# A change to a kernel

A Trainium2 kernel in raw Bass. Each change is traced through the code before it is run; then its result is given, and at the end why.

## The inputs

From the reference program:

~~~python
D_MODEL = 1024
BATCH = 1
SEQ = 128
DEPTH = 2
DEC_BATCH = 1
DEC_SEQ = 512
PAST_LEN = 128
GRID_W = 64
ATTN_WIDTH = 512
N_HEADS = 8
N_KV_HEADS = 2
HEAD_DIM = 64
GQA = N_HEADS // N_KV_HEADS
ROPE_THETA = 10000.0
ROT_PAIRS = HEAD_DIM // 4
Q_BLOCK = 128
SSM_WIDTH = 512
SSM_HEADS = 8
SSM_HEAD_DIM = 64
SSM_GROUPS = 2
SSM_STATE = 64
CONV_W = 5
CHUNK = 128
N_EXPERTS = 16
EC_FACTOR = 2
EXPERT_FF = 1024
EPS = 1e-6
MIX_WIDTH = ATTN_WIDTH + SSM_WIDTH
Q_DIM = N_HEADS * HEAD_DIM
KV_DIM = N_KV_HEADS * HEAD_DIM
BC_DIM = SSM_GROUPS * SSM_STATE
CONV_DIM = SSM_WIDTH + 2 * BC_DIM
IN_DIM = Q_DIM + 2 * KV_DIM + CONV_DIM + SSM_WIDTH + 2 * SSM_HEADS
SPLITS = (Q_DIM, Q_DIM + KV_DIM, Q_DIM + 2 * KV_DIM, Q_DIM + 2 * KV_DIM + CONV_DIM,
          Q_DIM + 2 * KV_DIM + CONV_DIM + SSM_WIDTH)
kernel_name = "hybrid_attn_ssd_ec_diffusion_step"
~~~

The reference program's inputs, by name, type and shape:

~~~text
x_prompt: float32 [1, 128, 1024]
x_sample: float32 [1, 512, 1024]
cache_k: float32 [1, 2, 128, 2, 64]
cache_v: float32 [1, 2, 128, 2, 64]
state_ssm: float32 [1, 2, 2, 8, 64, 64]
c: float32 [1, 1024]
c_ctx: float32 [1024]
norm1: float32 [2, 1024]
norm2: float32 [2, 1024]
ada_w: float32 [2, 1024, 6144]
ada_b: float32 [2, 6144]
w_in: float32 [2, 1024, 2064]
conv_w: float32 [2, 5, 768]
conv_b: float32 [2, 768]
q_norm: float32 [2, 64]
k_norm: float32 [2, 64]
A_log: float32 [2, 2, 8]
dt_bias: float32 [2, 2, 8]
d_skip: float32 [2, 8]
ssm_norm: float32 [2, 512]
w_out: float32 [2, 1024, 1024]
w_router: float32 [2, 1024, 16]
w_gate: float32 [2, 16, 1024, 1024]
w_up: float32 [2, 16, 1024, 1024]
w_down: float32 [2, 16, 1024, 1024]
~~~

## The kernel

This version passes the check below. Parts that the changes do not touch are left out, as marked.

~~~python
from contextlib import ExitStack
import numpy as np
import concourse.bass as bass
from concourse import mybir
F32 = mybir.dt.float32
F32R = mybir.dt.float32r
I32 = mybir.dt.int32
U32 = mybir.dt.uint32
ALU = mybir.AluOpType
ACT = mybir.ActivationFunctionType
AX = mybir.AxisListType
P = 128
D = 1024
KD = D // P
LAYERS = 2
CTX, LAT = 128, 512
TOK = CTX + LAT
NT = TOK // P
HD = 64
HEADS, KVH = 8, 2
GQ = HEADS // KVH
# ... lines 22 to 28 left out
EXP = 16
CAP_L, CAP_C = 64, 16
SLOT = CAP_L + CAP_C
GRP = 32
# ... lines 33 to 35 left out
PAD = 3 * GRP
MAIN = 768
REST = 256
# ... lines 39 to 45 left out
CL = CW + LAT
# ... lines 47 to 50 left out
def build(nc, x_prompt, x_sample, cache_k, cache_v, state, vrows, bparams, rope, ada_first, ada_rest, w_in, w_out,
          w_router, w_exp, x_res, new_k, new_v, new_h):
    ctx = ExitStack()
    with ctx:
# ... lines 55 to 58 left out
        RA = sb("RA", [P, NT * D])
        ident = sb("ident", [P, P])
# ... lines 61 to 94 left out
        idx_g = sb("idx_g", [SLOT, 1], I32)
# ... lines 96 to 106 left out
        RC = tb("RC", [P, NT * D])
# ... lines 108 to 111 left out
        xe = sb("xe", [P, KD, PAD])
        hdT = sb("hdT", [P, KD, PAD])
        ada1 = sb("ada1", [P, KD, 2 * D])
        PS = ctx.enter_context(nc.psum_tensor("PS", [P, 8 * 512], F32))
        def bank(b, n=512):
            return PS[:, b * 512:b * 512 + n]
        x_t = RA[:, :].rearrange("p (t d) -> p t d", t=NT)
# ... lines 119 to 129 left out
        g1b = RE[:, 0:2 * D].rearrange("p (s d) -> p s d", s=2)
        junk = RE[:, 2 * D:3 * D]
        optmp = RF[:, 0:D]
        halves = RA[:, :].rearrange("p (t c) -> p t c", t=NT)
# ... lines 134 to 138 left out
        qtmp = [a.rearrange("p (h d) -> p h d", h=HEADS) for a in (RA[:, 4096:4352], RA[:, 4352:4608], RE[:, 3200:3456], RE[:, 3456:3712])]
# ... lines 140 to 149 left out
        Gm = [halves[:, 2 + i, 0:512].rearrange("p (r g c) -> p r g c", r=2, g=2) for i in range(2)]
        xskip = arena[:, 5120:6144].rearrange("p (r c) -> p r c", r=2)
        ytmp2 = arena[:, W_Q:W_Q + 1024].rearrange("p (r c) -> p r c", r=2)
        xw = [arena[:, 4096 + 1024 * i:5120 + 1024 * i] for i in range(4)]
# ... lines 154 to 160 stand in the diff
        wb = RE[0:HROW + EXP, HALF:2 * HALF]
        topv = RE[0:HROW + EXP, 2 * HALF:2 * HALF + CAP_L]
        mrg = RE[0:EXP, 2 * HALF + CAP_L:2 * HALF + 4 * CAP_L].rearrange("p (i c) -> p i c", i=3)
        lgT = RF[:, 0:TOK]
        xs_early = [arena[:, t * D:(t + 1) * D] for t in range(4)] + [arena[:, W_Q:W_Q + D]]
        oneh = arena[0:SLOT, W_Q + D:W_Q + D + TOK]
        junk0 = arena[:, W_Q + 2 * D:W_Q + 3 * D]
        primes = []
        class Signal:
            def __init__(self, name, per, unit=1, primed=False):
                self.sem = ctx.enter_context(nc.semaphore(name))
                self.per, self.unit = per, unit
                self.one = int(primed)
                if primed:
                    primes.append(self.sem)
            def at(self, l, n):
                return l * (self.per * self.unit) + (n * self.unit + self.one)
        class Chain:
# ... lines 179 to 183 left out
            def link(self, ins):
                self.n += 1
                ins.then_inc(self.sem, 1)
# ... lines 187 to 193 left out
        vec_in = Signal("vec_in", 2, 16)
# ... lines 195 to 208 left out
        vec_ps = Signal("vec_ps", 1)
# ... lines 210 to 311 left out
        idx_rdy = Signal("idx_rdy", EXP + 2)
        idxs_rdy = Signal("idxs_rdy", EXP)
        held = Signal("held", 2 * EXP + 1, primed=True)
# ... lines 315 to 327 stand in the diff
        g2_rdy = Signal("g2_rdy", 1)
        TG_PS, TG_DVE, TG_ACT = (0, 10, 15), (0, 5, 8), (0, 5, 7)
        def unit(u):
# ... lines 331 to 335 left out
        xT_view = PS[:, 3072:4096].rearrange("p (b c) -> p b c", b=2)[:, :, 0:4 * SLOT].rearrange("p b (j s) -> p b j s", s=SLOT)
# ... lines 337 to 341 left out
        def place(n):
# ... lines 343 to 346 left out
        def _(sp):
# ... lines 348 to 370 left out
            for l in range(LAYERS):
# ... lines 372 to 381 left out
                if l:
                    sp.wait_ge(landed.sem, landed.at(l, 0) - 1)
                    sp.dma_start(arena[:, 0:4 * D].rearrange("p (t d) -> p t d", d=D), x_res[0:4 * P, :].rearrange("(t p) d -> p t d", p=P)
# ... lines 385 to 389 left out
                if l:
                    sp.wait_ge(dn_used.sem, dn_used.at(l, 0))
# ... lines 392 to 422 left out
                def down_parts(E):
                    for j in range(2):
                        sp.wait_ge(dn_used.sem, 2 * E + j)
# ... lines 426 to 475 left out
        def _(pe):
            mm = nc.tensor.matmul
            def vectors_turned(l):
                pe.wait_ge(vec_in.sem, vec_in.at(l, 2))
                nc.tensor.transpose(bank(0, VROWS), vr[0:VROWS, :], ident[0:VROWS, 0:VROWS]).then_inc(vec_ps.sem, 1)
            def first_modulation(l, chunks):
                for c in chunks:
                    if c % 2 == 0:
                        pe.wait_ge(ada_in[c // 2].sem, ada_in[c // 2].at(l, 1))
                    for q in range(4):
                        last = mm(PS[32 * q:32 * q + 2, 512:1024], silc[:, c, :], ada1[:, c, q * 512:(q + 1) * 512],
                                  start=(c == 0), stop=(c == KD - 1), skip_group_check=True)
                if c == KD - 1:
                    last.then_inc(ada_used.sem, 1)
            def first_rows(l):
# ... lines 491 to 493 left out
                for i in range(4):
                    last = nc.tensor.transpose(PS[:, 512 + i * P:512 + (i + 1) * P], mrows[:, i * P:(i + 1) * P], ident[:, :])
                last.then_inc(mod_ps.sem, 1)
            def last_rows_spread(l):
                pe.wait_ge(oh_rdy.sem, oh_rdy.at(l - 1, 1))
                for t in range(NT):
                    if t >= 3:
                        pe.wait_ge(x_add.sem, x_add.at(l - 1, t - 2))
                    for h in range(2):
                        o = last_rows(t) + 512 * h
                        last = mm(PS[:, o:o + 512], oneh[:, t * P:(t + 1) * P], ys[:, h * 512:(h + 1) * 512], start=True, stop=True)
# ... lines 505 to 507 left out
            def transpose_groups(l, groups):
                for g in groups:
# ... lines 510 to 512 left out
                    for i in range(4):
                        t, j = (0, 4 * g + i) if g < 2 else (1 + i, g - 2)
                        if i == 0 and g in (0, 2):
                            pe.wait_ge(xn_rdy.sem, xn_rdy.at(l, NT if g else 1))
                        src = xs_early[t] if l else x_t[:, t, :]
                        last = nc.tensor.transpose(bank(group_bank(l, g))[:, i * P:(i + 1) * P], src[:, j * P:(j + 1) * P], ident[:, :])
                    last.then_inc(tg_ps.sem, 1)
# ... lines 520 to 528 stand in the diff
                last.then_inc(xT_ps.sem, 1)
            def gate_up(l, e, E):
                pe.wait_ge(xe_rdy.sem, l * (EXP + 1) + (e + 1))
                for k in range(KD):
# ... lines 533 to 551 stand in the diff
                for k in range(KD):
                    if k % 4 == 0:
                        pe.wait_ge(ew_in[4 + k // 4].sem, E * 16 + 16)
                    w = down_weights(k)
                    flags = dict(stop=(k == KD - 1), skip_group_check=True)
                    first = k == 0
                    tok = lambda grp: hdT[:, k, GRP * grp:GRP * (grp + 1)]
                    for q in range(3):
                        mm(PS[GRP * q:GRP * (q + 1), 1536:2048], tok(q), w[:, 0:512], start=first, **flags)
                    for grp in range(2):
                        mm(PS[96:P, 1536 + grp * REST:1536 + (grp + 1) * REST], tok(grp), w[:, MAIN:D],
                           start=first and grp == 0, **flags)
                    for q in range(3):
                        mm(PS[GRP * q:GRP * (q + 1), 2048:2304], tok(q), w[:, 512:MAIN], start=first, **flags)
                    last = mm(PS[96:P, 2048:2304], tok(2), w[:, MAIN:D], start=first, **flags)
                    if k % 4 == 3:
                        last.then_inc(dn_used.sem, 1)
            pe.wait_ge(dve_consts, 4)
            pe.wait_ge(pool_consts, 5)
            for l in range(LAYERS):
# ... lines 572 to 583 left out
                def project(width, lhs, rhs, midway=None):
# ... lines 585 to 589 left out
                    o = place(n) * 512
                    for k in range(KD):
# ... lines 592 to 596 left out
                        last = mm(PS[:, o:o + width], lhs(k), rhs(k), start=(k == 0), stop=(k == KD - 1))
                    last.then_inc(ip_ps.sem, 1)
                    n += 1
                def rest_of_modulation(c):
                    pe.wait_ge(ada2_in[c % 2].sem, ada2_in[c % 2].at(l, c // 2 + 1))
                    for b in range(2):
                        for q in range(4):
                            last = mm(PS[32 * q:32 * q + 2, (6 + b) * 512:(7 + b) * 512], silc[:, c, :],
                                      ada2[:, c % 2, (4 * b + q) * 512:(4 * b + q + 1) * 512],
                                      start=(c == 0), stop=(c == KD - 1), skip_group_check=True)
                    last.then_inc(ada2_used.sem, 1)
                def conv_tokens(t):
# ... lines 609 to 612 left out
                    for c in range(5):
                        last = nc.tensor.transpose(PS[:, 2048 + c * P:2048 + (c + 1) * P], cv[:, c, conv_cols(t)], ident[:, :])
                    last.then_inc(tok_ps.sem, 1)
                def sums():
                    pe.wait_ge(ip_ev.sem, ip_ev.at(l, 17))
                    pe.wait_ge(a_rdy.sem, a_rdy.at(l, 1))
                    mm(PS[:, 1024:1064], upto[:, :], adt[:, :, 0:8], start=True, stop=True)
                    mm(PS[:, 1064:1104], since[:, :], adt[:, :, 8:16], start=True, stop=True)
                    mm(PS[:, 1104:1144], ones[:, :], adt[:, :, 0:8], start=True, stop=True)
                    mm(PS[:, 1144:1184], ones[:, :], adt[:, :, 8:16], start=True, stop=True).then_inc(cs_ps.sem, 1)
# ... lines 623 to 689 left out
                def within_chunk(t):
                    if t:
                        pe.wait_ge(yd_ev.sem, yd_ev.at(l, t))
                    for r in range(2):
                        pe.wait_ge(w_rdy.sem, w_rdy.at(l, 2 * t + r + 1))
                        pe.wait_ge(xdt_rdy.sem, xdt_rdy.at(l, 2 * t + r + 1))
                        for h in range(8):
                            last = mm(PS[:, 2048 + h * HD:2048 + (h + 1) * HD], EW[t % 2][:, r, h * P:(h + 1) * P],
                                      xdt[t % 2][:, r, h * HD:(h + 1) * HD], start=(r == 0 and h == 0), stop=(r == 1),
                                      skip_group_check=True)
# ... lines 700 to 781 left out
                def qk(u):
# ... lines 783 to 785 left out
                    if u == 0:
                        for m in range(GQ):
                            for g in range(KVH):
                                rows = slice(g * HD, (g + 1) * HD)
                                last = mm(PS[:, 3072 + g * 512 + m * P:3072 + g * 512 + (m + 1) * P], qT[rows, 0, m * P:(m + 1) * P], kT[rows, 0:P],
                                          start=True, stop=True)
                    else:
                        for o, n_, k0 in ((0, LAT, 2 * P), (LAT, P, P)):
                            for g in range(KVH):
                                rows = slice(g * HD, (g + 1) * HD)
# ... lines 796 to 859 left out
                for g in range(5):
# ... lines 861 to 865 left out
                    b = bank((4, 5, 6, 2, 3)[g])
                    for i in range(4):
                        t, j = (1 + i, 3 + g) if g else (0, 4 + i)
                        last = nc.tensor.transpose(b[:, i * P:(i + 1) * P], cat[:, t, j * P:(j + 1) * P], ident[:, :])
# ... lines 870 to 873 left out
                def normed_tile(t):
# ... lines 875 to 878 left out
                    for j in range(KD):
                        o = (4 + 2 * (t % 2)) * 512 + j * P
                        last = nc.tensor.transpose(PS[:, o:o + P], x_t[:, t, j * P:(j + 1) * P], ident[:, :])
                    last.then_inc(tg_ps.sem, 1)
                for t in range(NT):
# ... lines 884 to 888 left out
                    for hlf in range(2):
                        for k in range(KD):
                            o = (t % 2) * 1024 + hlf * 512
                            w = KD * IN_DIM + k * D + hlf * 512
                            last = mm(PS[:, o:o + 512], hT[:, k, t * P:(t + 1) * P], arena[:, w:w + 512],
# ... lines 894 to 898 left out
                def router(o, t0, t1):
                    pe.wait_ge(tg_dve.sem, tg_dve.at(l, TG_DVE[2] + t1))
                    pe.wait_ge(tg_act.sem, tg_act.at(l, TG_ACT[2] + t1))
                    for k in range(0, KD, 4):
                        for q in range(4):
                            last = mm(PS[32 * q:32 * q + EXP, o:o + (t1 - t0) * P], wr[:, k + q, :], hT[:, k + q, t0 * P:t1 * P],
                                      start=(k == 0), stop=(k + 4 == KD), skip_group_check=True)
                    return last
                def logits_turned(o, t0, t1):
                    for t in range(t0, t1):
                        last = nc.tensor.transpose(PS[:, o + (t - t0) * P:o + (t - t0 + 1) * P], lgT[:, t * P:(t + 1) * P], ident[:, :])
# ... lines 910 to 921 left out
                for t in range(NT):
                    last = nc.tensor.transpose(PS[0:EXP, t * P:(t + 1) * P], aff[:, t, :], ident[:, :])
                last.then_inc(affT_ps.sem, 1)
                for s in range(2):
                    for j in range(KD):
                        o = 2048 + (s * KD + j) * P
                        last = nc.tensor.transpose(PS[:, o:o + P], mod[:, 40 + j, s:s + 1].to_broadcast([P, P]), ident[:, :])
                last.then_inc(g2_ps.sem, 1)
                pe.wait_ge(top_rdy.sem, top_rdy.at(l, 1))
                for i in range(2):
                    last = nc.tensor.transpose(PS[0:SLOT, 1024 + i * P:1024 + (i + 1) * P], top[:, i, :], ident[:, :])
# ... lines 933 to 951 stand in the diff
                    first_modulation(l + 1, range(4))
                down(l * EXP + EXP - 1)
                if l + 1 < LAYERS:
# ... lines 955 to 957 left out
        def _(act):
# ... lines 959 to 963 left out
            def move_groups(l, amp, shift):
                for g in range(1, 10, 2):
                    act.wait_ge(tg_ps.sem, tg_ps.at(l, g + 1))
                    b = bank(group_bank(l, g))
# ... lines 968 to 973 left out
            def put(out, in_, a, s):
                if a is None:
                    return A(out, in_, ACT.Copy)
                if s is None:
                    return A(out, in_, ACT.Copy, scale=a)
                return A(out, in_, ACT.Identity, scale=a, bias=s)
            def shifted(l, t):
                act.wait_ge(tg_ps.sem, tg_ps.at(l, TG_PS[2] + t + 1))
                for j in range(4, KD):
                    o = (4 + 2 * (t % 2)) * 512 + j * P
                    last = put(hT[:, j, t * P:(t + 1) * P], PS[:, o:o + P], amp2[:, j, min(t, 1):min(t, 1) + 1],
                               mod[:, 24 + j, min(t, 1):min(t, 1) + 1])
# ... lines 986 to 1004 stand in the diff
                    act.dma_start(x_t[:, 1:NT, :], x_sample.rearrange("(t p) d -> p t d", p=P)).then_inc(x_in.sem, 16)
                act.wait_ge(vp_rdy.sem, vp_rdy.at(l, 1))
                if l == 0:
                    A(silc[:, :, :].rearrange("p k s -> p s k"), vp[:, R_C:R_C + 16].rearrange("p (s k) -> p s k", s=2),
                      ACT.Silu).then_inc(silc_rdy.sem, 1)
                def rows_copied():
                    act.wait_ge(ada_used.sem, ada_used.at(l, 1))
                    act.wait_ge(rows0.sem, rows0.at(l, 1))
                    for q in range(4) if l else (0, 1):
                        last = A(mrows[32 * q:32 * q + 2, :], PS[32 * q:32 * q + 2, 512:1024], ACT.Copy)
# ... lines 1015 to 1031 left out
                def evac(out, in_):
                    nonlocal n
                    act.wait_ge(ip_ps.sem, ip_ps.at(l, n + 1))
                    A(out, in_, ACT.Copy).then_inc(ip_ev.sem, 1)
                    n += 1
                def conv_silu(c):
                    act.wait_ge(conv_rdy.sem, conv_rdy.at(l, c + 1))
                    A(cv[:, c, :], cv[:, c, :], ACT.Silu).then_inc(xs_rdy.sem, 1)
                for c in range(NC_):
                    evac(xin[:, c, CW + 2:CW + 2 + LAT], bank(place(n)))
                    evac(xin[:, c, 2:2 + CTX], bank(place(n), CTX))
# ... lines 1043 to 1047 left out
                def keys_evac(t):
                    nonlocal n
                    b = bank(place(n))
                    act.wait_ge(ip_ps.sem, ip_ps.at(l, n + 1))
                    A(kv_t[:, t, :], b[:, 0:256], ACT.Copy)
                    A(dtr[:, t, :], b[:, 256:272], ACT.Copy).then_inc(ip_ev.sem, 1)
                    n += 1
                def queries_evac(t):
                    evac(q_t[:, t, :].rearrange("p (m g d) -> p g m d", m=GQ, g=KVH),
                         bank(place(n)).rearrange("p (g m d) -> p g m d", g=KVH, m=GQ))
                def tokens_evac(t):
                    act.wait_ge(tok_ps.sem, tok_ps.at(l, t + 1))
                    A(tokx[:, t, :], PS[:, 2048:2688], ACT.Copy).then_inc(tok_ev.sem, 1)
# ... lines 1061 to 1072 left out
                def queries_out(t):
                    act.wait_ge(qT_ps.sem, qT_ps.at(l, t + 1))
                    A(qT[:, t, 0:512], bank((5, 1, 2, 3, 1)[t]), ACT.Copy).then_inc(qT_rdy.sem, 1)
# ... lines 1076 to 1110 left out
                for t in range(NT):
                    if t == 0:
                        act.wait_ge(hf_ps.sem, hf_ps.at(l, 1))
                        act.wait_ge(h0_ps.sem, h0_ps.at(l, 1))
                        A(hst[:, :, :, :].rearrange("p r m c -> p (r m c)"), bank(6), ACT.Copy).then_inc(hf_ev.sem, 1)
# ... lines 1116 to 1122 left out
                    A(z_t[:, t, :], bank(place(n)), ACT.Silu).then_inc(ip_ev.sem, 1)
                    n += 1
                    if t == NT - 2:
                        act.wait_ge(kT_ps.sem, kT_ps.at(l, 1))
                        A(kT, PS[:, 1024:1792], ACT.Copy).then_inc(kT_rdy.sem, 1)
# ... lines 1128 to 1136 left out
                def unnormed(n):
# ... lines 1138 to 1140 left out
                    A(o_sb, bank(7), ACT.Copy).then_inc(o_cp.sem, 1)
# ... lines 1142 to 1165 left out
                A(g1b[:, 0, :], PS[:, 0:1024], ACT.Copy)
                A(g1b[:, 1, :], PS[:, 1024:2048], ACT.Copy).then_inc(g1_rdy.sem, 1)
                unnormed(GQ)
                for g in (1, 3):
                    act.wait_ge(tg_ps.sem, tg_ps.at(l, TG_PS[1] + g + 1))
                    A(hT[:, 3 + g, CTX:TOK], bank((4, 5, 6, 2, 3)[g]), ACT.Copy, scale=vp[:, R_SN + g - 1:R_SN + g]).then_inc(tg_act.sem, 1)
# ... lines 1172 to 1183 left out
                A(lgT[:, 0:3 * P], PS[:, 1024:1024 + 3 * P], ACT.Copy).then_inc(lg_cp.sem, 1)
                shifted(l, NT - 1)
                act.wait_ge(lg_ps.sem, lg_ps.at(l, 2))
                A(lgT[:, 3 * P:TOK], PS[:, 1536:1536 + 2 * P], ACT.Copy).then_inc(lg_cp.sem, 1)
# ... lines 1188 to 1190 left out
                act.wait_ge(stored.sem, stored.at(l, 2 * NT))
                A(g2r[0:CAP_L, :], PS[0:CAP_L, 3072:4096], ACT.Copy)
                for st in range(2):
# ... lines 1194 to 1204 stand in the diff
            chain = Chain(dve, "dve_chain", DVE_LINKS)
            first = Chain(dve, "dve_first", DVE_FIRST)
            loop = Chain(dve, "dve_loop", DVE_LOOP)
            link = chain.link
            def also(sig, ins, l, n):
                ins.then_inc(sig.sem, 1)
# ... lines 1211 to 1219 left out
            def move_groups(l, amp, shift):
                for g in range(0, 10, 2):
                    dve.wait_ge(tg_ps.sem, tg_ps.at(l, g + 1))
                    b = bank(group_bank(l, g))
# ... lines 1224 to 1234 left out
                return V.tensor_scalar(out, in_, a, s, ALU.mult, ALU.add)
            def column(ch, l, e, i, out, sig):
                ins = V.tensor_scalar(out, col[:, i, bass.ds(e, 1)] if not isinstance(e, int) else col[:, i, e:e + 1],
# ... lines 1238 to 1262 stand in the diff
                V.tensor_scalar(gcur[:, :].unsqueeze(2), gall[:, :, e:e + 1] if isinstance(e, int) else gall[:, :, bass.ds(e, 1)],
                                1.0, None, ALU.mult).then_inc(idxs_rdy.sem, 1)
                dve.wait_ge(idxs_rdy.sem, E + 1)
                dve.wait_ge(dn_used.sem, 2 * E + 3)
                V.scalar_tensor_tensor(ys[:, 0:MAIN], PS[0:SLOT, 1536:1536 + MAIN], gcur[0:SLOT, 0:1], g2r[:, 0:MAIN],
                                       ALU.mult, ALU.mult)
                for g, n in enumerate((GRP, GRP, CAP_C)):
                    o = 1536 + g * REST
                    ins = V.scalar_tensor_tensor(ys[GRP * g:GRP * g + n, MAIN:D], PS[PAD:PAD + n, o:o + REST], gcur[PAD:PAD + n, g:g + 1],
                                                 g2x[0:n, g // 2, :], ALU.mult, ALU.mult)
                ins.then_inc(ys_rdy.sem, 1)
            def vectors_in(l):
                dve.wait_ge(vec_ps.sem, vec_ps.at(l, 1))
                also(vp_rdy, V.tensor_copy(vp[:, :], bank(0, VROWS)), l, 1)
                V.memset(mrows, 0.0).then_inc(rows0.sem, 1)
            def last_slots(l):
                dve.wait_ge(iota_ps.sem, iota_ps.at(l, 1))
                for t in range(NT):
                    ins = V.tensor_scalar(oneh[:, t * P:(t + 1) * P], PS[0:SLOT, 1024:1024 + P], float(t * P - 1), col[:, 1, EXP - 1:EXP],
                                          ALU.add, ALU.is_equal)
                ins.then_inc(oh_rdy.sem, 1)
# ... lines 1284 to 1293 left out
            for l in range(LAYERS):
# ... lines 1295 to 1297 left out
                def rows_copied():
                    dve.wait_ge(ada_used.sem, ada_used.at(l, 1))
                    dve.wait_ge(rows0.sem, rows0.at(l, 1))
                    for q in (2, 3):
                        ins = V.tensor_copy(mrows[32 * q:32 * q + 2, :], PS[32 * q:32 * q + 2, 512:1024])
                    ins.then_inc(rows_dve.sem, 1)
                def modulation(b, place):
                    src = place.rearrange("p (i q c) -> p q i c", i=4, q=4)[:, :, :, 0:2]
                    return V.tensor_tensor(mod[:, 16 * b:16 * b + 16, :].rearrange("p (q i) s -> p q i s", q=4), src,
                                           vp[:, 16 * b:16 * b + 16].rearrange("p (q i) -> p q i", q=4).unsqueeze(3).broadcast_to([P, 4, 4, 2]), ALU.add)
                def first_rows():
# ... lines 1309 to 1311 left out
                    link(modulation(0, bank(1)))
# ... lines 1313 to 1318 left out
                def added(t):
                    dve.wait_ge(oh_ps.sem, oh_ps.at(l - 1, t + 1))
                    o = last_rows(t)
                    V.tensor_tensor(xs_early[t], PS[:, o:o + D], xs_early[t], ALU.add).then_inc(x_add.sem, 1)
                if l:
# ... lines 1324 to 1326 left out
                    mean_eps(l, 0, 0, D)
# ... lines 1328 to 1345 left out
                for c in range(NC_):
                    dve.wait_ge(tap0.sem, tap0.at(l, c + 1))
                    for w in range(1, CONV_W):
                        r_ = R_CW + w * NC_ + c
                        ins = V.scalar_tensor_tensor(cv[:, c, :], xin[:, c, w:w + CL], vp[:, r_:r_ + 1], cv[:, c, :], ALU.mult, ALU.add)
                        if w < CONV_W - 1:
                            link(ins)
                    ins.then_inc(conv_rdy.sem, 1)
# ... lines 1354 to 1375 left out
                for q in (2, 3):
                    ins = V.tensor_copy(mrows2[32 * q:32 * q + 2, :, :], PS[32 * q:32 * q + 2, 3072:4096].rearrange("p (b c) -> p b c", b=2))
                ins.then_inc(rows_dve2.sem, 1)
# ... lines 1379 to 1382 left out
                for h in range(KVH):
# ... lines 1384 to 1393 left out
                    ins = V.tensor_tensor(hi, ktmp[2], ktmp[3], ALU.add)
                    if h == KVH - 1:
                        ins.then_inc(k_rdy.sem, 1)
# ... lines 1397 to 1405 left out
                for g in range(2):
                    rows = slice(g * HD, (g + 1) * HD)
# ... lines 1408 to 1434 left out
                def masked(t):
                    dve.wait_ge(G_ps.sem, G_ps.at(l, 2 * t + 2))
                    for r in range(2):
                        G2 = bank(5, 256).rearrange("p (g c) -> p g c", g=2)
                        ins = V.tensor_tensor(Gm[t % 2][:, r, :, :], G2, (upto, since)[r][:, :].unsqueeze(1).broadcast_to([P, 2, P]), ALU.mult)
                    also(gm_rdy, ins, l, t + 1)
                def weights(t):
                    for r in range(2):
                        dve.wait_ge(e_rdy.sem, e_rdy.at(l, 2 * t + r + 1))
                        for g in range(2):
                            e_ = EW[t % 2][:, r, g * 512:(g + 1) * 512].rearrange("p (h i) -> p h i", h=GQ)
                            ins = V.tensor_tensor(e_, e_, Gm[t % 2][:, r, g, :].unsqueeze(1).broadcast_to([P, GQ, P]), ALU.mult)
                        ins.then_inc(w_rdy.sem, 1)
                masked(0)
                weights(0)
                for s in range(4):
                    dve.wait_ge(S_ps.sem, S_ps.at(l, s + 1))
                    if s == 0:
                        V.tensor_copy(hctx.rearrange("p r c -> p (r c)"), bank(4)).then_inc(h_rdy.sem, 1)
# ... lines 1454 to 1459 left out
                def tile_out(t):
                    y = cat[:, t, 512:1024]
                    dve.wait_ge(skip_rdy.sem, skip_rdy.at(l, t + 1))
                    if t:
                        dve.wait_ge(y_ps.sem, y_ps.at(l, t))
                        for r in range(2):
                            off = PS[:, 3072:4096].rearrange("p (g r c) -> p g r c", g=2, r=2)[:, :, r, :].rearrange("p g (h c) -> p g h c", c=HD)
                            ins = V.tensor_tensor(ytmp2[:, r, :].rearrange("p (g h c) -> p g h c", g=2, c=HD), off,
# ... lines 1468 to 1506 left out
                def attended(n):
# ... lines 1508 to 1510 left out
                    V.tensor_tensor(out, shape(bank(7)), shape(o_sb), ALU.mult).then_inc(o_ev.sem, 1)
                def maxima(u):
                    t, m = unit(u)
                    dve.wait_ge(s_ps.sem, s_ps.at(l, u + 1))
                    for g in range(KVH):
                        if u == 0:
                            ins = V.tensor_reduce(nmax[:, 0, :, g:g + 1], bank(6 + g).rearrange("p (m s) -> p m s", m=GQ),
                                                  AX.X, ALU.max, negate=True)
                        else:
                            ins = V.tensor_reduce(nmax[:, t, m, g:g + 1], PS[:, g * 1024:g * 1024 + LAT + P], AX.X, ALU.max, negate=True)
                        ins.then_inc(max_rdy.sem, 1)
# ... lines 1522 to 1539 left out
                for g in (0, 2, 4):
                    dve.wait_ge(tg_ps.sem, tg_ps.at(l, TG_PS[1] + g + 1))
                    b = bank((4, 5, 6, 2, 3)[g])
                    if g:
                        ins = V.tensor_scalar(hT[:, 3 + g, CTX:TOK], b, vp[:, R_SN + g - 1:R_SN + g], None, ALU.mult)
                    else:
                        for i in range(4):
                            ins = V.tensor_scalar(hT[:, 4 + i, 0:CTX], b[:, i * P:(i + 1) * P], vp[:, R_SN + i:R_SN + i + 1], None, ALU.mult)
                    ins.then_inc(tg_dve.sem, 1)
# ... lines 1549 to 1551 left out
                def shifted(t):
                    dve.wait_ge(tg_ps.sem, tg_ps.at(l, TG_PS[2] + t + 1))
                    st = min(t, 1)
                    for j in range(4):
                        o = (4 + 2 * (t % 2)) * 512 + j * P
                        ins = V.tensor_scalar(hT[:, j, t * P:(t + 1) * P], PS[:, o:o + P], amp2[:, j, st:st + 1], mod[:, 24 + j, st:st + 1],
                                              ALU.mult, ALU.add)
                    ins.then_inc(tg_dve.sem, 1)
# ... lines 1560 to 1563 left out
                for t in range(NT - 1):
                    dve.wait_ge(op_ps.sem, op_ps.at(l, t + 1))
                    also(x2_rdy, gated(t, slice(0, D), op_ev, t + 1), l, t + 1)
                    if t:
                        shifted(t - 1)
                    mean_eps(l, 2, t, D)
# ... lines 1570 to 1578 left out
                mean_eps(l, 2, NT - 1, D)
# ... lines 1580 to 1583 left out
                for i, (o, t0, t1) in enumerate(((3072, 0, 3), (3584, 3, 5))):
                    dve.wait_ge(lgt_ps.sem, lgt_ps.at(l, i + 1))
                    lg = PS[:, o:o + (t1 - t0) * P].rearrange("p (t q c) -> p t q c", t=t1 - t0, q=4)[:, :, :, 0:EXP].rearrange("p t q e -> p t e q")
                    ins = V.tensor_reduce(aff[:, t0:t1, :], lg, AX.X, ALU.add)
                link(ins)
# ... lines 1589 to 1601 left out
                for i in range(CAP_L // 8):
# ... lines 1603 to 1605 left out
                    if i + 1 < CAP_L // 8:
                        ins = V.match_replace(nxt, topv[:, o], cur, -1.0)
                        V.max_index(topu[:, o], topv[:, o], cur)
                        link(ins)
# ... lines 1610 to 1628 left out
                V.memset(xe[:, :, SLOT:PAD], 0.0)
                V.tensor_copy(gall[0:SLOT, 0, :], PS[0:SLOT, 1024:1024 + EXP])
                for g, n in enumerate((GRP, GRP, CAP_C)):
                    V.tensor_copy(gall[PAD:PAD + n, g, :], PS[GRP * g:GRP * g + n, 1024:1024 + EXP])
                also(col_rdy, V.tensor_copy(col[:, :, 0:EXP], PS[0:SLOT, 1024:1280].rearrange("p (i e) -> p i e", i=2)[:, :, 0:EXP]), l, 1)
# ... lines 1634 to 1651 stand in the diff
                    vectors_in(l + 1)
                    last_slots(l)
                rows_out(l, EXP - 1, l * EXP + EXP - 1)
        @block.gpsimd
        def _(pool):
# ... lines 1657 to 1662 left out
            G.memset(ident[:, :], 0.0).then_inc(pool_consts, 1)
            pool.wait_ge(pool_consts, 2)
            pool.wait_ge(dve_consts, 4)
            G.affine_select(out=ident[:, :], in_=ident[:, :], compare_op=ALU.not_equal, fill=1.0, base=0,
# ... lines 1667 to 1675 left out
            def gather():
                G.indirect_dma_start(out=xg, out_offset=None, in_=xn_dram[:, :],
                                     in_offset=bass.IndirectOffsetOnAxis(ap=idx_g[:, 0:1], axis=0),
                                     ).then_inc(gathered.sem, 16)
            def scatter(E, before):
                pool.wait_ge(ys_rdy.sem, E + 2)
                hold_here(before)
                G.indirect_dma_start(out=x_res[:, :], out_offset=bass.IndirectOffsetOnAxis(ap=idx_s[:, 0:1], axis=0),
# ... lines 1684 to 1688 left out
            for l in range(LAYERS):
# ... lines 1690 to 1742 left out
                pool.wait_ge(stored.sem, stored.at(l, 2 * NT))
                pool.wait_ge(tg_ps.sem, tg_ps.at(l, 20))
                pool.wait_ge(idx_rdy.sem, idx_rdy.at(l, 1))
# ... lines 1746 to 1752 stand in the diff
                next_gather(1, held.at(l, 1))
                next_gather(2, held.at(l, 2))
                with pool.Fori(1, EXP - 1) as e:
                    E = l * EXP + e
# ... lines 1757 to 1764 left out
                pool.wait_ge(gathered.sem, gathered.at(l, EXP + 1))
            land(LAYERS * EXP - 1)
DVE_LINKS, DVE_FIRST, DVE_LOOP = 101, 2, 1
def rope_table():
    t = np.arange(LAT)
    inv = (10000.0 ** (-np.arange(16, dtype=np.float32) / np.float32(16))).astype(np.float32)
    ang = np.concatenate([(t // GRID_W).astype(np.float32)[:, None] * inv,
                          (t % GRID_W).astype(np.float32)[:, None] * inv], axis=1)
    tab = np.zeros((TOK, 64), np.float32)
    tab[:, 0:32] = 1.0
    tab[CTX:, 0:32] = np.cos(ang)
    tab[CTX:, 32:64] = np.sin(ang)
    return np.ascontiguousarray(tab.reshape(NT, P, 64).transpose(1, 0, 2))
def by_pairs(w_out):
    heads = w_out[:, 0:HEADS * HD].reshape(LAYERS, KVH, GQ, HD, D).transpose(0, 2, 1, 3, 4).reshape(LAYERS, HEADS * HD, D)
    return np.concatenate([heads, w_out[:, HEADS * HD:]], axis=1)
def input_groups(w_in):
    by_rows = lambda w: w.reshape(LAYERS, KD, P, -1).transpose(0, 2, 1, 3).reshape(LAYERS, P, -1)
    chunks = [by_rows(w_in[..., 768 + c * P:768 + (c + 1) * P]) for c in range(NC_)]
    steps = np.concatenate([w_in[..., 512:768], w_in[..., 2048:2064]], axis=-1)
    return np.concatenate([by_rows(w_in[..., 1536:2048]), *chunks, by_rows(steps), by_rows(w_in[..., 0:512])], axis=-1)
def expert_slabs(w_gate, w_up, w_down):
# ... lines 1787 to 1794 stand in the diff
    from concourse.bass_utils import run_bass_kernel_spmd
    a = {k: np.asarray(v) for k, v in inputs.items()}
    L = LAYERS
    both = lambda v: np.broadcast_to(v.reshape(1, 8, P), (L, 8, P))
    arrays = {
        "x_prompt": a["x_prompt"].reshape(CTX, D),
        "x_sample": a["x_sample"].reshape(LAT, D),
        "cache_k": a["cache_k"].reshape(L, P, P),
        "cache_v": a["cache_v"].reshape(L, P, P),
        "state": a["state_ssm"].reshape(L, 2, HEADS, HD, HD),
        "vrows": np.concatenate([
            a["ada_b"].reshape(L, 48, P), a["norm1"].reshape(L, 8, P), a["norm2"].reshape(L, 8, P),
            a["ssm_norm"].reshape(L, 4, P), a["conv_b"].reshape(L, NC_, P),
            a["conv_w"].reshape(L, CONV_W * NC_, P), both(a["c_ctx"]), both(a["c"])], axis=1),
        "bparams": np.concatenate([
            a["q_norm"], a["k_norm"], a["A_log"].reshape(L, 16), a["dt_bias"].reshape(L, 16), a["d_skip"]], axis=1),
        "rope": rope_table(),
        "ada_first": a["ada_w"][..., 0:2 * D], "ada_rest": a["ada_w"][..., 2 * D:], "w_in": input_groups(a["w_in"]), "w_out": by_pairs(a["w_out"]), "w_router": a["w_router"],
        "w_exp": expert_slabs(a["w_gate"], a["w_up"], a["w_down"]),
    }
    arrays = {k: np.ascontiguousarray(v) for k, v in arrays.items()}
    outs = {"x_res": (TOK, D), "new_k": (L, P, P), "new_v": (L, P, P), "new_h": (L, 2, HEADS, HD, HD)}
# ... lines 1817 to 1821 left out
    x = np.asarray(r["x_res"])
    return (x[0:CTX].reshape(1, CTX, D), x[CTX:TOK].reshape(1, LAT, D),
            np.asarray(r["new_k"]).reshape(1, L, CTX, KVH, HD), np.asarray(r["new_v"]).reshape(1, L, CTX, KVH, HD),
            np.asarray(r["new_h"]).reshape(1, L, 2, HEADS, HD, HD))
~~~

## The check

Each version is built for the chip and then run in the instruction-level simulator with its race detector on. The run must end, and the outputs must be finite and agree with the reference within bounds. A version can fail by a data race, a semaphore race, a deadlock, NaN or inf, wrong values, a read of memory that it has not written, or a refusal by the build. The simulator fills memory that was never written with NaN and refuses most reads of bytes that still belong to an earlier tile.

## Change 1, to the kernel above

~~~diff
--- before.py
+++ after.py
@@ -154,7 +154,9 @@
         sqtmp = RF[:, 2048:2560]
         xg = RA[0:SLOT, 0:D]
         ys = RA[0:SLOT, D:2 * D]
-        hid = RA[:, 2 * D:2 * D + MAIN]
+        hid = RA[:, 2 * D:2 * D + MAIN].rearrange("p (g c) -> p g c", g=3)
+        xq = RA[:, 4 * D:4 * D + KD * PAD].rearrange("p (j s) -> p j s", j=KD)
+        xg_rows = RA[0:PAD, 0:D].rearrange("p (j c) -> p j c", j=KD)
         g2r = RA[0:SLOT, 3 * D:4 * D]
         g2x = RA[96:P, 3 * D:3 * D + 2 * REST].rearrange("p (s c) -> p s c", s=2)
         wa = RE[0:HROW + EXP, 0:HALF]
@@ -315,13 +317,13 @@
         gathered = Signal("gathered", EXP + 1, 16)
         scattered = Signal("scattered", EXP, 16)
         landed = Signal("landed", EXP, primed=True)
-        xT_ps = Signal("xT_ps", EXP + 1)
+        xT_ps = Signal("xT_ps", 1)
+        xq_rdy = Signal("xq_rdy", EXP)
         xe_rdy = Signal("xe_rdy", EXP + 1)
         gu_used = Signal("gu_used", 4 * EXP)
         dn_used = Signal("dn_used", 2 * EXP, primed=True)
-        sg_rdy = Signal("sg_rdy", 3 * EXP)
-        hm_rdy = Signal("hm_rdy", 3 * EXP)
-        ht_ps = Signal("ht_ps", EXP)
+        sg_rdy = Signal("sg_rdy", EXP)
+        hm_rdy = Signal("hm_rdy", EXP)
         hd_rdy = Signal("hd_rdy", EXP)
         ys_rdy = Signal("ys_rdy", EXP, primed=True)
         g2_ps = Signal("g2_ps", 1)
@@ -520,9 +522,8 @@
             def transposed(l, use):
                 pe.wait_ge(tg_dve.sem, tg_dve.at(l, (TG_DVE[1:] + (13,))[use]))
                 pe.wait_ge(tg_act.sem, tg_act.at(l, (TG_ACT[1:] + (12,))[use]))
-            def tokens_in(l, e):
-                n = l * (EXP + 1) + e
-                pe.wait_ge(gathered.sem, n * 16 + 16)
+            def first_tokens(l):
+                pe.wait_ge(gathered.sem, l * (EXP + 1) * 16 + 16)
                 for k in range(8):
                     o = (6 + k // 4) * 512 + (k % 4) * SLOT
                     last = nc.tensor.transpose(PS[:, o:o + SLOT], xg[:, k * P:(k + 1) * P], ident[0:SLOT, 0:SLOT])
@@ -533,19 +534,12 @@
                     if k % 2 == 0:
                         pe.wait_ge(ew_in[k // 2].sem, E * 16 + 16)
                     w = gate_up_weights(k)
-                    for c in range(3):
+                    for g in range(3):
                         for q in range(4):
-                            grp, col_ = (q, c) if q < 3 else (c, 3)
-                            last = mm(PS[GRP * q:GRP * (q + 1), c * 512:(c + 1) * 512], xe[:, k, GRP * grp:GRP * (grp + 1)],
-                                      w[:, col_, :], start=(k == 0), stop=(k == KD - 1), skip_group_check=True)
+                            last = mm(PS[GRP * q:GRP * (q + 1), g * 512:(g + 1) * 512], xe[:, k, GRP * g:GRP * (g + 1)],
+                                      w[:, q, :], start=(k == 0), stop=(k == KD - 1), skip_group_check=True)
                     if k % 2:
                         last.then_inc(gu_used.sem, 1)
-            def hidden(E):
-                pe.wait_ge(hm_rdy.sem, 3 * E + 3)
-                for j in range(6):
-                    o = 2560 + j * P if j < 4 else (6 + j - 4) * 512 + 384
-                    last = nc.tensor.transpose(PS[:, o:o + P], hid[:, j * P:(j + 1) * P], ident[:, :])
-                last.then_inc(ht_ps.sem, 1)
             def down(E):
                 pe.wait_ge(ys_rdy.sem, E + 1)
                 pe.wait_ge(hd_rdy.sem, E + 1)
@@ -933,19 +927,12 @@
                 last.then_inc(col_ps.sem, 1)
                 pe.wait_ge(col_rdy.sem, col_rdy.at(l, 1))
                 pe.wait_ge(g2_rdy.sem, g2_rdy.at(l, 1))
-                tokens_in(l, 0)
+                first_tokens(l)
                 gate_up(l, 0, l * EXP)
-                tokens_in(l, 1)
-                pe.wait_ge(xe_rdy.sem, xe_rdy.at(l, 2))
-                hidden(l * EXP)
                 with pe.Fori(1, EXP) as e:
                     E = l * EXP + e
                     gate_up(l, e, E)
-                    pe.wait_ge(hd_rdy.sem, E)
-                    tokens_in(l, e + 1)
                     down(E - 1)
-                    pe.wait_ge(xe_rdy.sem, l * (EXP + 1) + (e + 2))
-                    hidden(E)
                 if l + 1 < LAYERS:
                     vectors_turned(l + 1)
                     mm(PS[:, 1024:1024 + P], ones[:, :], upto[:, :], start=True, stop=True).then_inc(iota_ps.sem, 1)
@@ -986,19 +973,9 @@
                 last.then_inc(tg_act.sem, 1)
             def silu_gate(E):
                 act.wait_ge(gu_used.sem, 4 * E + 4)
-                A(hid[0:PAD, 0:512], PS[0:PAD, 0:512], ACT.Silu).then_inc(sg_rdy.sem, 1)
-                A(hid[0:PAD, 512:MAIN], PS[0:PAD, 1024:1024 + REST], ACT.Silu).then_inc(sg_rdy.sem, 1)
-                A(hid[PAD:P, :].rearrange("p (g c) -> p g c", g=3),
-                  PS[PAD:P, 0:1536].rearrange("p (g c) -> p g c", g=3)[:, :, 0:REST], ACT.Silu).then_inc(sg_rdy.sem, 1)
-            def hidden_in(E):
-                act.wait_ge(ht_ps.sem, E + 1)
-                low = bank(5).rearrange("p (j s) -> p j s", j=4)
-                high = PS[:, 3072:4096].rearrange("p (j s) -> p j s", j=2)[:, :, 384:512]
-                A(hdT[:, 0:4, :], low[:, :, 0:PAD], ACT.Copy)
-                A(hdT[:, 4:6, :], high[:, :, 0:PAD], ACT.Copy)
-                for g in range(2):
-                    A(hdT[:, 6:8, GRP * g:GRP * (g + 1)], low[:, 2 * g:2 * g + 2, PAD:P], ACT.Copy)
-                A(hdT[:, 6:8, 2 * GRP:PAD], high[:, :, PAD:P], ACT.Copy).then_inc(hd_rdy.sem, 1)
+                if not isinstance(E, int) or E:
+                    act.wait_ge(hd_rdy.sem, E)
+                A(hid, PS[:, 0:1536].rearrange("p (g c) -> p g c", g=3)[:, :, 0:REST], ACT.Silu).then_inc(sg_rdy.sem, 1)
             for l in range(LAYERS):
                 if l == 0:
                     act.dma_start(x_t[:, 0, :], x_prompt).then_inc(x_in.sem, 16)
@@ -1194,11 +1171,8 @@
                     A(g2x[:, st, :], PS[PAD:P, 3072 - 1024 * st + MAIN:3072 - 1024 * st + D], ACT.Copy)
                 A(g2r[CAP_L:SLOT, :], PS[CAP_L:SLOT, 2048:3072], ACT.Copy).then_inc(g2_rdy.sem, 1)
                 silu_gate(l * EXP)
-                hidden_in(l * EXP)
                 with act.Fori(1, EXP) as e:
-                    E = l * EXP + e
-                    silu_gate(E)
-                    hidden_in(E)
+                    silu_gate(l * EXP + e)
         @block.vector
         def _(dve):
             V = nc.vector
@@ -1238,25 +1212,38 @@
                                       1.0, None, ALU.mult)
                 if sig:
                     ins.then_inc(sig.sem, 1)
-            def tokens_in(ch, l, e):
-                n = l * (EXP + 1) + e
-                dve.wait_ge(xT_ps.sem, n + 1)
+            def first_tokens(ch, l):
+                dve.wait_ge(xT_ps.sem, xT_ps.at(l, 1))
+                scaled(ch, xT_view)
+            def scaled(ch, place):
                 for i, (m, op) in enumerate(((amp2[:, :, :], ALU.mult), (mod[:, 24:32, :], ALU.add))):
                     for st, a, w in ((1, 0, CAP_L), (0, CAP_L, CAP_C)):
                         v = m[:, :, st:st + 1].rearrange("p (b j) s -> p b j s", b=2).broadcast_to([P, 2, 4, w])
-                        rows = xT_view[:, :, :, a:a + w]
+                        rows = place[:, :, :, a:a + w]
                         out = xe[:, :, a:a + w].rearrange("p (b j) s -> p b j s", b=2) if i else rows
                         ins = V.tensor_tensor(out, rows, v, op)
                     if i == 0:
                         ch.link(ins)
                 ins.then_inc(xe_rdy.sem, 1)
+            def tokens_turned(l, e):
+                dve.wait_ge(gathered.sem, (l * (EXP + 1) + e) * 16 + 16)
+                dve.wait_ge(xe_rdy.sem, l * (EXP + 1) + e)
+                for g in range(3):
+                    for q in range(4):
+                        ins = V.transpose(xq[GRP * q:GRP * (q + 1), :, GRP * g:GRP * (g + 1)],
+                                          xg_rows[GRP * g:GRP * (g + 1), :, GRP * q:GRP * (q + 1)])
+                ins.then_inc(xq_rdy.sem, 1)
+            def tokens_in(ch, l, e):
+                dve.wait_ge(xq_rdy.sem, l * EXP + e)
+                scaled(ch, xq.rearrange("p (b j) s -> p b j s", b=2))
             def times_up(E):
-                rest = PS[PAD:P, 0:1536].rearrange("p (g c) -> p g c", g=3)[:, :, REST:512]
-                hrest = hid[PAD:P, :].rearrange("p (g c) -> p g c", g=3)
-                for i, (h_, up) in enumerate(((hid[0:PAD, 0:512], PS[0:PAD, 512:1024]),
-                                              (hid[0:PAD, 512:MAIN], PS[0:PAD, 1024 + REST:1536]), (hrest, rest))):
-                    dve.wait_ge(sg_rdy.sem, 3 * E + (i + 1))
-                    V.tensor_tensor(h_, h_, up, ALU.mult).then_inc(hm_rdy.sem, 1)
+                dve.wait_ge(sg_rdy.sem, E + 1)
+                V.tensor_tensor(hid, hid, PS[:, 0:1536].rearrange("p (g c) -> p g c", g=3)[:, :, REST:512], ALU.mult).then_inc(hm_rdy.sem, 1)
+            def hidden_turned(E):
+                dve.wait_ge(hm_rdy.sem, E + 1)
+                dve.wait_ge(dn_used.sem, 2 * E + 1)
+                V.transpose(hdT[:, :, :].rearrange("p b (g s) -> p g b s", g=3),
+                            hid.rearrange("p g (b r) -> p g b r", r=GRP)).then_inc(hd_rdy.sem, 1)
             def rows_out(l, e, E):
                 dve.wait_ge(landed.sem, E + 1)
                 column(None, l, e, 1, idx_s[:, :], None)
@@ -1634,18 +1621,22 @@
                 chain.end()
                 first.start(l)
                 column(first, l, 0, 1, idx_g[:, :], idx_rdy)
-                tokens_in(first, l, 0)
+                first_tokens(first, l)
                 column(first, l, 1, 1, idx_g[:, :], idx_rdy)
+                tokens_turned(l, 1)
+                column(first, l, 2, 1, idx_g[:, :], idx_rdy)
                 times_up(l * EXP)
                 tokens_in(first, l, 1)
-                column(first, l, 2, 1, idx_g[:, :], idx_rdy)
+                hidden_turned(l * EXP)
                 first.end()
                 with dve.Fori(1, EXP) as e:
                     E = l * EXP + e
                     loop.start(l * (EXP - 1) + e - 1)
+                    tokens_turned(l, e + 1)
+                    column(loop, l, e + 2, 1, idx_g[:, :], idx_rdy)
                     times_up(E)
                     tokens_in(loop, l, e + 1)
-                    column(loop, l, e + 2, 1, idx_g[:, :], idx_rdy)
+                    hidden_turned(E)
                     rows_out(l, e - 1, E - 1)
                     loop.end()
                 if l + 1 < LAYERS:
@@ -1746,7 +1737,10 @@
                 hold_here(held.at(l, 0))
                 gather()
                 def next_gather(e, before):
-                    pool.wait_ge(xT_ps.sem, l * (EXP + 1) + e)
+                    if isinstance(e, int) and e == 1:
+                        pool.wait_ge(xT_ps.sem, xT_ps.at(l, 1))
+                    else:
+                        pool.wait_ge(xq_rdy.sem, l * EXP + e - 1)
                     pool.wait_ge(idx_rdy.sem, idx_rdy.at(l, 1) + e)
                     hold_here(before)
                     gather()
@@ -1787,8 +1781,8 @@
     n = LAYERS * EXP
     g = w_gate.reshape(n, 4, 2, P, FF).transpose(0, 1, 3, 2, 4)
     u = w_up.reshape(n, 4, 2, P, FF).transpose(0, 1, 3, 2, 4)
-    d = w_down.reshape(n, 2, 4, P, D).transpose(0, 1, 3, 2, 4).reshape(n, 2, P, 4096)
-    gu = np.concatenate([g[..., 0:512], u[..., 0:512], g[..., 512:MAIN], u[..., 512:MAIN], g[..., MAIN:], u[..., MAIN:]], axis=-1)
+    d = w_down.reshape(n, 4, KD, GRP, D).transpose(0, 2, 1, 3, 4).reshape(n, 2, 4, P, D).transpose(0, 1, 3, 2, 4).reshape(n, 2, P, 4096)
+    gu = np.concatenate([w[..., q * REST:(q + 1) * REST] for q in range(4) for w in (g, u)], axis=-1)
     return np.concatenate([gu.reshape(n, 4, P, 4096), d], axis=1).reshape(n, 6 * P, 4096)
 def kernel(**inputs):
     import concourse.bacc as bacc
~~~

### Trace

1. Hunks in order.
- Views: `hid` becomes [128, 3, 256] at RA columns 2048:2816. New `xq` is at RA 4096:4864. `xg_rows` covers rows 0:96 of RA 0:1024.
- Signals: `xT_ps` has 1 per layer, `xq_rdy` is new with 16 per layer, `sg_rdy` and `hm_rdy` drop to 16 per layer, and `ht_ps` is gone.
- PE: `first_tokens` replaces `tokens_in`. `gate_up` writes token group g to bank g and feature quarter q to partition quadrant q. `hidden` is removed.
- PE loop: only `gate_up`, then `down(E - 1)`.
- ACT: one Silu into `hid`, and `hidden_in` is removed.
- DVE: new `tokens_turned` and `hidden_turned`; `scaled` is shared; `times_up` is one instruction over banks 0-2.
- DVE order: turn, column, times_up, tokens_in, hidden_turned, rows_out.
- Pool: the gather waits on `xq_rdy`.
- Host: gate/up columns and down rows are permuted.

2. Weight layout. Host slab q holds gate and up columns q*256:(q+1)*256, so `w[:, q, :]` is 256 gate then 256 up. PSUM partition 32q+s in bank g holds token 32g+s, gate in columns 0:256 and up in 256:512. `hid[32q+s, g, c]` is therefore feature 256q+c. With 32x32 blocks turned in place, `hdT[32q+r, b, 32g+s]` is feature 256q+32b+r. The host's `reshape(n, 4, KD, GRP, D).transpose(0, 2, 1, 3, 4)` puts exactly that row at chunk b, partition 32q+r. The values agree.

3. Token turn. Input rows 32g+s, chunk j, column 32q+r go to `xq[32q+r, j, 32g+s]`, which is the layout of xT. Are rows 80:96 of `xg_rows` written? The gather fills only 80 rows. The others hold `x_t` tile 0, which spans 128 partitions, and their results land in xq slots 80:96. `scaled` reads only 0:64 and 64:80, so they reach nothing.
The Trainium skill's Vector page gives VectorE a transpose in 32x32 blocks between SBUF operands. It does not say how many free dims the instruction takes. All operands start in quadrants, and the two-input instructions on `xq` start at partition 0.

4. Gather counts, layer 0. Gather 1 waits for xT_ps 1, the end of the PE reads of `xg`. Gather 2 waits for xq_rdy 1, the end of `tokens_turned(1)`. Gather 16 waits for xq_rdy 15. Layer 1, gather 2 waits for 17 = 16 + 1. Sixteen turns per layer match `Signal("xq_rdy", EXP)`. `idx_g` for e+2 is rewritten after `tokens_turned(l, e + 1)` has waited for gather e+1, so its reader is finished.

5. `xq` reuse. `tokens_turned(l, e)` waits for xe_rdy 17l+e, the end of the previous `scaled`. `tokens_in` waits for xq_rdy 16l+e. Chain links come to 2 in `first` and 1 in `loop`, the constants `DVE_FIRST, DVE_LOOP = 2, 1`. The first xq write follows a gather that waited for `stored` at 2*NT and for tg_ps 20, so tile 4 of `x_t` is free.

6. `hid` and `hdT` reuse. Silu E waits for hd_rdy E, after turn E-1; for E = 16 the integer branch also waits. `hidden_turned(E)` waits for dn_used 2E+1. With one primed and two per expert, that is the end of `down(E-1)`.

7. Could the loop deadlock? At e = 1: gate_up(1) needs xe_rdy 2 from `tokens_in(1)`. `down(0)` needs ys_rdy 1 (primed) and hd_rdy 1. DVE's `hidden_turned(1)` waits for dn_used 3, which `down(0)` gives. `rows_out(0)` waits for the same 3. At e = 15 the same shape holds with 31. No cycle appears in the printed lines; the Pool loop body is partly left out.

8. Banks 0-2 inside the loop. `gate_up(e)` overwrites banks read by Silu and `times_up` of E-1. Its wait on xe_rdy e+1 is met by `tokens_in(e)`, issued on the Vector queue after `times_up(E-1)`. The PSUM page describes that queue as strict FIFO, and `times_up` itself waited for sg_rdy. The loop therefore keeps this order without the old hm_rdy wait.

9. Which waits left with `hidden`? `pe.wait_ge(hm_rdy.sem, 3 * E + 3)` is gone, and with it the wait on xe_rdy e+2 at the end of each trip. What follows the last trip? For l = 0, e = 15, PE runs gate_up(15) and down(14), leaves the loop, then runs `vectors_turned(1)`. That transposes into `bank(0, VROWS)`. Next comes `mm(PS[:, 1024:1024 + P], ones..., upto...)` into bank 2, then `first_modulation(1, range(4))` into bank 1.

10. What reads banks 0-2 then? `silu_gate(15)` waits for gu_used 64 and reads PS 0:1536. `times_up(15)` waits for sg_rdy 16 and reads the up halves of the same three banks. Does a PE wait after gate_up(15) cover them?
- down(14) waits for ys_rdy 15, which is `rows_out(13)`, in DVE trip 14.
- It waits for hd_rdy 15, which is `hidden_turned(14)`, also in trip 14.
- It waits for ew_in of expert 14, a weight load.
- `vectors_turned` waits for vec_in at (1, 2), the load of `vr`.
- The iota matmul has no wait of its own.
None of these is signalled by Silu 15 or `times_up(15)`. The first wait reaching them is ys_rdy 16 in `down(15)`, after all three writes.

11. Can the left-out `vr` load supply the order? Its SP waits are not printed. The printed SP waits near the end of layer 0 are dn_used 30 and 31 for down weights 15, which come from PE halves of down(14). Those carry at most what PE had already observed. An unseen wait on hm_rdy or hd_rdy 16 would be required; the old code had no need of one, since `hidden(15)` held PE back.

12. Consequence. PE writes and ACT/DVE reads meet on banks 0, 1 and 2 without an order. The Trainium skill's PSUM page makes simultaneous use of one bank and quadrant by two engines a collision. down(14) lasts a while and may hide the overlap in time. DVE trip 15 starts with `tokens_turned(0, 16)`, which waits for a gather before `times_up(15)` can issue, so nothing bounds the lag. If PE wins, expert 15's up product also takes wrong data.

13. Elsewhere at the end of a layer: `last_slots` waits for iota_ps on DVE after `times_up(15)`, so it is harmless. xe after the last trip was freed by sg_rdy.

14. Weighing. Layouts, counts and slot reuse hold. The one fault is the lost hm_rdy wait before the tail of layer 0. The accesses are unordered on every schedule, and wrong values would need a late DVE as well. The forecast is a race report on PSUM banks 0-2 between PE's next-layer work and the last expert's Silu and multiply.

Verdict before the run: it fails with a data race (chance of passing: 12 in 100).

### Result

The version failed with a data race.

~~~text
PsumBankConflict: PSUM bank conflict (core 0): PE WRITE(PS) and the earlier DVE READ(PS) both use PSUM bank 0, partitions 0-31, and nothing orders them: the earlier instruction is DVE instruction #842 and engine PE is only synchronized with DVE instructions through #828.
Prior Instruction I-5880 : DVE TensorTensor wait:S[sg_rdy]>=R[DVE_tmp_5852] out=[dt.float32@RA_set+2048:[[5120, 128], [1, 768]]] in=[dt.float32@RA_set+2048:[[5120, 128], [1, 768]], dt.float32@PS_set+256:[[4096, 128], [512, 3], [1, 256]]] op=AluOpType.mult  update:S[hm_rdy]++1
Current Instruction I-2139 :  PE Matmult wait:S[vec_in]>=64 out=[dt.float32@PS_set:[[4096, 128], [1, 120]]] in=[dt.float32@ident_set:[[128, 120], [1, 120]], dt.float32@vr_set:[[128, 120], [1, 128]]] start_tensor_calc=True stop_tensor_calc=True is_transpose=True tile_size=(128, 128) tile_position=(0, 0)  update:S[vec_ps]++1
~~~

## Trying a fix

Steps 9, 10 and 12 found this: I-2139, the vec_ps transpose in `vectors_turned(1)`, overwrites bank 0 while I-5880, `times_up(15)`, DVE #842, reads it; PE knows DVE only through #828. One wait for the last `hm_rdy` before PE's three tail writes orders banks 0-2.

~~~diff
--- before.py
+++ after.py
@@ -935,4 +935,5 @@
                     down(E - 1)
                 if l + 1 < LAYERS:
+                    pe.wait_ge(hm_rdy.sem, hm_rdy.at(l, EXP))
                     vectors_turned(l + 1)
                     mm(PS[:, 1024:1024 + P], ones[:, :], upto[:, :], start=True, stop=True).then_inc(iota_ps.sem, 1)
~~~

`hm_rdy.at(0, EXP)` is 16, the increment of `times_up(15)`, which itself waited for Silu 15 through `sg_rdy`, so both readers are covered. No cycle follows: that multiply needs gate_up(15), `hidden_turned(14)` and gather 16, none of which needs PE's tail. The remaining risk is a fault that this one hid, in layer 1's reuse of `RA` or in left-out lines; the printed counts and the later wait for hd_rdy 16 favour a pass. Chance of passing: 85 in 100.

The patched version passed the check.

The try says that I-2139 overwrites bank 0 while I-5880 reads it. The message says only that nothing orders the two, and their columns differ: the transpose writes columns 0:120 of the bank, and the multiply reads 256:512. They conflict because they share the bank and the partitions, not the bytes. The claim that no cycle follows rested in part on left-out lines of the Pool loop; the run ended, which bears it out.

The pass confirms, as far as the check goes, that the `hm_rdy` wait orders the tail writes on banks 0-2 and that nothing further was hidden; it cannot say what the patched version does on a chip, where it was not run. The patch cures the fault by waiting on the last reader's own completion. It gives up the overlap of the three tail writes with the last Silu and multiply and with what the multiply waits behind, such as gather 16 and its turn; the printed loop needs no second wait.

## Why change 1 failed

By the race detector's message, two engines that use one PSUM bank and the same partitions need an order between them. Before the change, PE's wait for `hm_rdy` in `hidden` supplied it on the last trip too. By the Trainium skill's PSUM page, engines that meet on one bank and quadrant raise `PSUM_COLLISION` and colliding reads mostly return wrong data, so a chip could be harmed whenever the accesses overlap in time (not run).

The trace in hindsight. Steps 9 and 10 decided it, by asking what PE runs after the last trip and listing its waits after `gate_up(15)` one by one. The failing run settles step 11, which rested in part on unseen lines: the left-out load of `vr` supplies no such order. Step 11 was also too narrow in asking for an unseen wait on `hm_rdy` or `hd_rdy` 16: a wait for any later Vector increment, such as `xe_rdy` 17 from `tokens_in(16)`, would have ordered the accesses too. Step 10's list leaves out the waits for `ada_in` in `first_modulation`, whose load is not printed either. They come after the writes to banks 0 and 2, so they could bear only on bank 1, which the message does not name.

Step 8 rested on the Vector queue being strict FIFO, so that the completion of `tokens_in(e)` also covers the multiply before it. The patched version adds a wait at the tail alone and leaves the loop's waits as they were. Its pass bears step 8 out as far as the check goes, and likewise the counts and slot reuse of steps 4 to 7.

To carry over. When a block that holds an engine's wait is removed from a loop, follow that engine past the last trip to its next writes of the same PSUM banks, and check that some remaining wait reaches the last trip's readers.
